# A change to a kernel

A Trainium2 kernel in raw Bass. Each change is traced through the code before it is run; then its result is given, and at the end why.

## The inputs

From the reference program:

~~~python
D_MODEL = 1024
BATCH = 1
SEQ = 512
DEPTH = 1
DEC_BATCH = 8
DEC_SEQ = 1
PAST_LEN = 4096
PAGE_SIZE = 128
HEAD_SIZE = 64
C_RWKV = D_MODEL // 2
N_RWKV_HEADS = C_RWKV // HEAD_SIZE
D_DECAY_LORA = 64
D_ICLR_LORA = 64
D_GATE_LORA = 128
GN_EPS = 64e-5
C_CONV = D_MODEL // 2
CONV_WIDTH = 31
N_MEM = 256
N_XHEADS = 4
XHEAD_DIM = D_MODEL // N_XHEADS
D_FF = -(-8 * D_MODEL // (3 * 256)) * 256
W_RWKV = 3 * C_RWKV + D_DECAY_LORA + D_ICLR_LORA + D_GATE_LORA
W_IN = W_RWKV + 2 * C_CONV + 2 * D_MODEL
NORM_EPS = 1e-6
LN_EPS = 1e-5
kernel_name = "rwkv7_conformer_gated_hybrid_step"
~~~

The reference program's inputs, by name, type and shape:

~~~text
x_prompt: float32 [1, 512, 1024]
x_sample: float32 [8, 1, 1024]
mem_prompt: float32 [1, 256, 1024]
state_rwkv: float32 [1, 8, 8, 64, 64]
state_shift: float32 [1, 8, 1792]
state_conv: float32 [1, 8, 30, 512]
cache_mem_k: float32 [1, 8, 256, 4, 256]
cache_mem_v: float32 [1, 8, 256, 4, 256]
w_in: float32 [1, 1024, 4864]
tshift_mu: float32 [1, 1792]
decay_w0: float32 [1, 512]
decay_w2: float32 [1, 64, 512]
iclr_a0: float32 [1, 512]
iclr_a2: float32 [1, 64, 512]
gate_g2: float32 [1, 128, 512]
k_k: float32 [1, 512]
k_a: float32 [1, 512]
r_k: float32 [1, 8, 64]
lnx_g: float32 [1, 512]
lnx_b: float32 [1, 512]
w_out_rwkv: float32 [1, 512, 1024]
glu_b: float32 [1, 1024]
conv_w: float32 [1, 31, 512]
conv_b: float32 [1, 512]
conv_ln_g: float32 [1, 512]
conv_ln_b: float32 [1, 512]
w_pw: float32 [1, 512, 1024]
b_pw: float32 [1, 1024]
merge_gate_b: float32 [1, 2048]
w_out: float32 [1, 1024, 1024]
g_mix_pre: float32 [1, 1024]
g_mix_post: float32 [1, 1024]
g_mem: float32 [1, 1024]
w_q: float32 [1, 1024, 1024]
w_k: float32 [1, 1024, 1024]
w_v: float32 [1, 1024, 1024]
w_o_x: float32 [1, 1024, 1024]
g_x_pre: float32 [1, 1024]
g_x_post: float32 [1, 1024]
g_ffn_pre: float32 [1, 1024]
g_ffn_post: float32 [1, 1024]
w_gate_up: float32 [1, 1024, 5632]
w_down: float32 [1, 2816, 1024]
~~~

## The kernel

This version passes the check below. Parts that the changes do not touch are left out, as marked.

~~~python
import concourse.bass as bass
from concourse import mybir
F32 = mybir.dt.float32
F32R = mybir.dt.float32r
ALU = mybir.AluOpType
ACT = mybir.ActivationFunctionType
AX = mybir.AxisListType
P = 128
D = 1024
KT = D // P
T = 512
B = 8
# ... lines 13 to 15 left out
NP = C // P
HS = 64
NC = T // HS
W_RWKV = 3 * C + 256
N_SHIFT = W_RWKV // P
# ... lines 21 to 26 stand in the diff
NORM_EPS, LN_EPS, GN_EPS = 1e-6, 1e-5, 64e-5
DECAY = -0.6065306597126334
LN_SCALE = 2.0 ** 30
LN_HALF = 10.397207708399179
VECTORS = [("decay_w0", 4), ("iclr_a0", 4), ("k_k", 4), ("k_a", 4), ("r_k", 4), ("lnx_g", 4), ("lnx_b", 4),
# ... lines 32 to 41 left out
B_O = 86
# ... lines 43 to 46 left out
TOK_S = B + T // 2
TOK = ((slice(0, TOK_S), slice(TOK_S, NT)), (slice(TOK_S, NT), slice(0, TOK_S)), (slice(0, TOK_S), slice(TOK_S, NT)))
TOK_N = ((TOK_S, NT - TOK_S), (NT - TOK_S, TOK_S), (TOK_S, NT - TOK_S))
# ... lines 50 to 86 left out
MIX_AHEAD = 5
# ... lines 88 to 95 left out
def hybrid_step_kernel(nc, A, O):
# ... lines 97 to 99 left out
    q_scratch = nc.dram_tensor("q_scratch", [B, D], F32, kind="Internal").ap()
# ... lines 101 to 125 left out
    h_hi = buf("h_hi", [P, KT, NT], F32R)
    h_lo = buf("h_lo", [P, KT, NT], F32R)
# ... lines 128 to 228 left out
    y_buf = buf("y_buf", [P, KT, NT])
# ... lines 230 to 239 left out
    stat_s = buf("stat_s", [B * XH // 2, 2, 2])
    q_tok = buf("q_tok", [B, D])
    cursor[0] -= 4 * D
    o_rows = buf("o_rows", [P, 2, B // 2 * XHD])
    cursor[0] -= 4 * B // 2 * XHD
    prob_t = buf("prob_t", [P, 2, T])
    assert cursor[0] <= small_base
    cursor[0] = attn_base
    cache = buf("cache", [P, CACHE_SLOTS, D])
    q_bc = buf("q_bc", [P, 2, D])
    cursor[0] = attn_base
    x_tok2 = buf("x_tok2", [P, T // P, D])
    xs_tok2 = buf("xs_tok2", [B, D])
    wy_hi = buf("wy_hi", [P, 2, KT, P], F32R)
    wy_lo = buf("wy_lo", [P, 2, KT, P], F32R)
    assert cursor[0] <= attn_base + 4 * D * 9
# ... lines 256 to 276 left out
    ys_tok = buf("ys_tok", [B, D])
    def y_tok(j):
        return w_raw[:, j].rearrange("p k c -> p (k c)")
    ps = nc.alloc_psum_tensor("ps", [P, 8, 512], F32)
    def sem(name):
        return nc.alloc_semaphore(name)
    w_landed = [sem(f"w_landed{i}") for i in range(RAW_SLOTS)]
    w_hi_ready, w_lo_ready, block_done = sem("w_hi_ready"), sem("w_lo_ready"), sem("block_done")
    out_taken = [sem("out_taken0"), sem("out_taken1")]
# ... lines 286 to 295 left out
    class Norm:
        squares, stats, rsqrt, scaled, hi, lo = (norm_squares, norm_stats, norm_rsqrt, norm_scaled, norm_hi, norm_lo)
# ... lines 298 to 332 left out
    def weights(b):
        if b == B_K:
            return kx_hi[:, :], kx_lo[:, :]
        if B_K < b < B_MIX:
            n = (b - B_K - 1) % 3
            return (sx_hi[:, :], sx_lo[:, :]) if n == 2 else (w_hi[:, n], w_lo[:, n])
        if B_SKEW[0] <= b < B_PLAIN:
            if b < B_O - 2:
                n, slots = (b - B_SKEW[0]) % 6, ((wy_hi, wy_lo), (wx_hi, wx_lo), (w_hi, w_lo))
            elif b < B_O:
                n, slots = b % 2, ((wx_hi, wx_lo),)
            else:
                n, slots = (b - B_O) % 6, ((wx_hi, wx_lo), (w_hi, w_lo), (wz_hi, wz_lo))
            hi, lo = slots[n // 2]
            return hi[:, n % 2], lo[:, n % 2]
        if B_LAST <= b < B_LAST + 4:
            return wh_hi[:, b - B_LAST], wh_lo[:, b - B_LAST]
        return w_hi[:, b % 2], w_lo[:, b % 2]
    def freed(b):
# ... lines 352 to 363 left out
        if B_SKEW[0] <= b < B_PLAIN:
            return b - 5
        if B_LAST <= b < B_LAST + 4:
            return B_DOWN
# ... lines 368 to 373 stand in the diff
    def turned_probs(h):
        if h < XH - 1:
            return prob_t[:, :, :]
        return y_buf[:, 2:4].rearrange("p k n -> p (k n)")[:, 0:2 * T].rearrange("p (m t) -> p m t", m=2)
# ... lines 378 to 380 left out
    def piece(pe, b, h, x_hi, x_lo, ks, x_ready=None, taken=None):
        hi, lo = weights(b)
        t = int(b >= B_O)
        for k in ks:
# ... lines 385 to 390 left out
            for n, (w, x) in enumerate(((hi, x_hi), (hi, x_lo), (lo, x_hi))):
                mm = nc.tensor.matmul(ps[:, 2 * (b % 2) + h, 0:TOK_N[t][h]], w[:, k, :], x[:, k, TOK[t][h]],
                                      start=(k == 0 and n == 0), stop=(k == KT - 1 and n == 2))
        if ks[-1] == KT - 1:
            mm.then_inc(block_done if h else a_done, 1)
    def dense(pe, b, s, x_hi, x_lo, kts=KT, k0=0, x0=0, width=HALF, parts=2, first=True, last=True,
              taken=None, x_ready=None, more=0):
        hi, lo = weights(b)
# ... lines 399 to 401 left out
        for k in range(k0, k0 + kts):
            if x_ready is not None:
                pe.wait_ge(x_ready[0], x_ready[1] + k + 1)
            for n, (w, x) in enumerate(((hi, x_hi), (hi, x_lo), (lo, x_hi))):
# ... lines 406 to 410 left out
        if k0 + kts == block_kts(b):
            mm.then_inc(block_done, 1)
    def wide_rows(slot):
        return slot.rearrange("p k c -> p (k c)").rearrange("p (k c) -> p k c", k=2)
    def dense_values(pe, a, u):
        b = B_V + 4 * a + u
        hi, lo = weights(b)
# ... lines 418 to 420 left out
        for kk in range(2):
            k = 2 * u + kk
            for n, (w, x) in enumerate(((hi, m_hi), (lo, m_hi), (hi, m_lo))):
# ... lines 424 to 426 left out
        mm.then_inc(block_done, 1)
# ... lines 428 to 431 left out
    def split_hi(b, more=0, more4=0):
        nc.scalar.wait_ge(w_landed[b % RAW_SLOTS], 16 * (b // RAW_SLOTS + 1) + 16 * more4)
        if freed(b) is not None:
            nc.scalar.wait_ge(block_done, freed(b) + more)
        kts = block_kts(b)
        nc.scalar.activation(weights(b)[0][:, 0:kts], w_raw[:, b % RAW_SLOTS, 0:kts], ACT.Copy).then_inc(w_hi_ready, 1)
    def square_parts(out, src, first):
        for r in range(2):
            for g in range(4):
                k = 4 * r + g
                nc.tensor.wait_ge(norm_squares, first + k + 1)
                mm = nc.tensor.matmul(out(slice(32 * g, 32 * g + 32)), model_mean[:, 0:32], src(k), start=(r == 0), stop=(r == 1))
        mm.then_inc(norm_stats, 1)
    def keep_parts(n, dst, src):
        nc.scalar.wait_ge(norm_stats, 2 * n - 1)
        nc.scalar.activation(dst, src, ACT.Copy, scale=32.0).then_inc(norm_rsqrt, 1)
    def sum_parts(n, out, src):
        nc.tensor.wait_ge(norm_rsqrt, 2 * n - 1)
        nc.tensor.matmul(out, model_mean[:, :], src, start=True, stop=True).then_inc(norm_stats, 1)
    def log_exp_table():
        nc.scalar.preload_act_table_set("natural_log_exp_and_others")
    def act_rsqrt(norm, out, src, eps_col):
        log_exp_table()
        nc.scalar.wait_ge(norm.stats, 2 * norm.turn + 2)
        link_a(nc.scalar.activation(out, src, ACT.Ln, bias=eps_col))
        nc.scalar.activation(out, out, ACT.Exp, scale=-0.5).then_inc(norm.rsqrt, 1)
    def act_split(norm, src, hi, tiles=KT):
        for k in range(tiles):
            nc.scalar.wait_ge(norm.scaled, norm.tiles + k + 1)
            nc.scalar.activation(hi[:, k], src[:, k], ACT.Copy).then_inc(norm.hi, 1)
    def dve_scale_split(norm, x, scale, gain, tmp, lo, hi, tiles=KT):
        nc.vector.wait_ge(norm.rsqrt, 2 * norm.turn + 2)
        for k in range(tiles + 1):
# ... lines 465 to 467 left out
            if k:
                nc.vector.wait_ge(norm.hi, norm.split + k)
                nc.vector.tensor_tensor(lo[:, k - 1], tmp[:, k - 1], hi[:, k - 1].bitcast(F32), ALU.subtract
                                        ).then_inc(norm.lo, 1)
# ... lines 472 to 478 left out
        return (W_RWKV + C + P * p, W_RWKV + P * p, W_RWKV + 2 * C + 2 * P * p, W_RWKV + 2 * C + 2 * P * p + P,
                P * (p + 1), P * (p + 5), P * (p + 9))[j]
    def weight_view(name):
        return A[name][0].rearrange("(k p) c -> p k c", p=P)
# ... lines 483 to 488 stand in the diff
    f_lo_ready, gn_centred, gn_mean_mm = sem("f_lo_ready"), sem("gn_centred"), sem("gn_mean_mm")
    gn_rsqrt, gn_scaled, gn_squares, gn_var_mm = sem("gn_rsqrt"), sem("gn_scaled"), sem("gn_squares"), sem("gn_var_mm")
    k_tok_ready, k_used, ln_centred, ln_mean = sem("k_tok_ready"), sem("k_used"), sem("ln_centred"), sem("ln_mean")
    ln_rsqrt, ln_squares, ln_var, mem_back = sem("ln_rsqrt"), sem("ln_squares"), sem("ln_var"), sem("mem_back")
    mem_landed, mem_stored, mem_taken, mem_turned = sem("mem_landed"), sem("mem_stored"), sem("mem_taken"), sem("mem_turned")
    merged, mixed_hi, mixed_lo, o_hi = sem("merged"), sem("mixed_hi"), sem("mixed_lo"), sem("o_hi")
    o_lo, o_kept, o_turned, prob_ready = sem("o_lo"), sem("o_kept"), sem("o_turned"), sem("prob_ready")
    prob_s_ready, prob_s_turned, prob_t_ready, prob_turned = sem("prob_s_ready"), sem("prob_s_turned"), sem("prob_t_ready"), sem("prob_turned")
# ... lines 497 to 502 left out
    vec_turned, weighed, win_landed, win_turned = sem("vec_turned"), sem("weighed"), sem("win_landed"), sem("win_turned")
# ... lines 504 to 507 left out
    cache_landed = [sem(f"cache_landed{i}") for i in range(CACHE_SLOTS)]
# ... lines 509 to 516 left out
    with nc.Block() as block:
        @block.sync
        def _(sp):
            def load(b, src, more=0, kts=KT):
                if not (isinstance(b, int) and b < RAW_SLOTS):
                    sp.wait_ge(w_lo_ready, b - RAW_SLOTS + 1 + more)
                sp.dma_start(w_raw[:, b % RAW_SLOTS, 0:kts], src).then_inc(w_landed[b % RAW_SLOTS], 16)
            def load_parameters():
                at = 0
                for name, rows in VECTORS:
                    src = A[name][0]
                    src = src if name == "r_k" else src.rearrange("(r p) -> r p", p=P)
                    src = src.rearrange("(r h) n -> r (h n)", h=2) if name == "r_k" else src
                    sp.dma_start(p_rows[at:at + rows, 1, :], src).then_inc(prm_landed, 16)
# ... lines 531 to 550 left out
            with sp.Fori(0, KT // 4) as i:
                for u in range(4):
                    load(B_GB + u, w_in_v[:, :, bass.ds(i * (4 * P) + (W_RWKV + 2 * C + D + P * u), P)], more=4 * i)
# ... lines 554 to 570 left out
            def load_cache(t):
                name, j = ("cache_mem_k", t) if t < 2 * B else ("cache_mem_v", t - 2 * B)
                if t == 0:
                    sp.wait_ge(x2_turned, 9)
                    sp.wait_ge(mem_stored, 32)
                if t == 9:
# ... lines 577 to 590 stand in the diff
                load_cache(t)
            for m in range(4):
                load(B_O + m, weight_view("w_o_x")[:, :, P * m:P * m + P])
            sp.wait_ge(q_taken, 1)
            sp.dma_start(q_scratch, q_tok[:, :]).then_inc(q_stored, 16)
# ... lines 596 to 601 stand in the diff
                if b == 1:
                    for m in range(4, 6):
                        load(B_O + m, weight_view("w_o_x")[:, :, P * m:P * m + P])
                while t < 4 * B and t - CACHE_SLOTS < 2 * (b - 1):
# ... lines 606 to 612 stand in the diff
            sp.wait_ge(shift_taken, 1)
            sp.dma_start(o_shift_p[0], shift_out[0:1].rearrange("p j n -> p (j n)")).then_inc(state_stored, 16)
            sp.dma_start(o_shift_s[0], shift_out[1:1 + B].rearrange("p j n -> p (j n)")).then_inc(state_stored, 16)
            sp.wait_ge(state_taken, 1)
# ... lines 617 to 638 left out
            for n, (j, d) in enumerate(LAST_ROWS):
                if n % 2 == 0:
                    sp.wait_ge(y_turn_v, 4 + n)
                    cols = slice(D // 2 * d, D // 2 * (d + 1))
# ... lines 643 to 648 left out
        def _(pool):
# ... lines 650 to 653 left out
            for t, v in ((stack_id, 0.0), (head_ones, 1.0), (head_mean, 1.0 / HS),
                         (model_mean, 1.0 / D), (conv_mean, 1.0 / C), (mask_s, 1.0), (mask_t, 1.0)):
                pool.memset(t[:], v).then_inc(consts_made, 1)
            for j, v in enumerate((NORM_EPS, GN_EPS, LN_EPS, LN_HALF)):
# ... lines 658 to 678 left out
            def split_lo(b, more=0):
                pool.wait_ge(w_hi_ready, b + 1 + more)
                kts = block_kts(b)
                hi, lo = weights(b)
                pool.tensor_tensor(lo[:, 0:kts], w_raw[:, b % RAW_SLOTS, 0:kts], hi[:, 0:kts].bitcast(F32),
                                   ALU.subtract).then_inc(w_lo_ready, 1)
            pool.wait_ge(consts_made, N_CONSTS)
            split_lo(0)
            split_lo(1)
            def split_lows(b0, end):
                with pool.Fori(0, (end - b0) // RAW_SLOTS) as i:
                    for u in range(RAW_SLOTS):
                        split_lo(b0 + u, more=RAW_SLOTS * i)
                for b in range(end - (end - b0) % RAW_SLOTS, end):
                    split_lo(b)
            split_lows(2, B_K)
            pool.wait_ge(conv_ready, 1)
            for b in range(B_K, B_K + 3):
                split_lo(b)
            pool.wait_ge(w_lo_ready, B_MIX)
            split_lows(B_MIX, B_OUT)
            split_lo(B_OUT)
            pool.wait_ge(w_lo_ready, B_OUT + 2)
            for b in range(B_OUT + 2, B_O + 3):
                split_lo(b)
            for b in range(B_O + 6, B_UP + 8):
                split_lo(b)
            split_lows(B_UP + 8, B_DOWN - 2)
            for b in range(B_DOWN - 2, N_BLOCKS):
                split_lo(b)
        @block.tensor
        def _(pe):
# ... lines 711 to 732 left out
            def turn_x(h, k):
                if k >= 6:
                    pe.wait_ge(*((n_mix.lo, n_mix.split + k - 5) if h else (x_scaled_v, 2 + k - 5)))
# ... lines 736 to 738 left out
            def first_highs(b, h, x_ready):
                hi = weights(b)[0]
# ... lines 741 to 746 left out
            def first_lows(b, h):
                lo = weights(b)[1]
# ... lines 749 to 752 left out
                mm.then_inc(block_done if h else x_turned, 1)
# ... lines 754 to 799 left out
            def step(p, k):
# ... lines 801 to 883 left out
                elif name == "y":
                    def out(c, h, apart):
                        return ps[fm(h), 5, HS * (c // 2):HS * (c // 2 + 1)] if apart else ps[fm(h), 4, HS * c:HS * (c + 1)]
                    def inner(c, h, m):
                        r, n, apart = rows(h, c % 2, False), c - c % 2 + h, c % 2 != h
# ... lines 889 to 1122 left out
            with pe.Fori(0, KT // 2) as i:
                for u in range(4):
                    b = B_MIX + u
                    dense(pe, b, b % 2, h_hi, h_lo, kts=KT // 2, x0=NP * (u % 2), taken=b // 2 + 2 * i, more=4 * i)
            def half_sum(t, h):
# ... lines 1128 to 1130 left out
                small(ps[:, 6, 0:TOK_N[t][h]], model_mean[:, :], sq_acc[:, TOK[t][h]]).then_inc(post_stats_mm, 1)
            def half_next(t, h):
# ... lines 1133 to 1135 left out
                square_parts(lambda r: ps[r, 7, 0:TOK_N[t][h]], lambda k: y_buf[:, k, TOK[t][h]], KT * (q + 1))
            def half_mean(t, h):
                q = 2 * t + h
                sum_parts(q + 2, ps[:, 7, 0:TOK_N[t][h]], y_buf[:, 0, TOK[t][h]])
# ... lines 1140 to 1155 left out
            def next_a(t, b0, taken):
                for m in range(6):
# ... lines 1158 to 1160 left out
                    if m == 3:
                        piece(pe, b, 0, h_hi, h_lo, range(2), taken=taken(m))
                        half_next(t, 1)
                        piece(pe, b, 0, h_hi, h_lo, range(2, 4))
                        half_mean(t, 1)
                        piece(pe, b, 0, h_hi, h_lo, range(4, KT))
                    else:
                        piece(pe, b, 0, h_hi, h_lo, every, taken=taken(m),
                              x_ready=(norm_lo, KT * (2 * t + 2)) if m == 0 else None)
            def next_b(t, b0):
                for m in range(6):
                    b = b0 + m
                    piece(pe, b, 1, h_hi, h_lo, every, taken=(out_taken[b % 2], b // 2),
                          x_ready=(norm_lo, KT * (2 * t + 3)) if m == 0 else None)
            mixed = (Rows(mx_hi, h_hi), Rows(mx_lo, h_lo))
# ... lines 1176 to 1191 left out
            def query_half(m, ks=range(KT)):
                b = B_Q + m
                piece(pe, b, 1, h_hi, h_lo, ks, taken=(out_taken[b % 2], query_taken(m)),
                      x_ready=(norm_lo, KT * 3) if m == Q_ORDER[0] else None)
            def turn_queries():
                pe.wait_ge(out_taken[0], query_taken(6) + 1)
                pe.wait_ge(out_taken[1], query_taken(7) + 1)
                for k in range(KT):
                    mm = tr(ps[0:B, 6 + k // 4, P * (k % 4):P * (k % 4) + P], y_buf[:, k, 0:B], ident[:, :])
                mm.then_inc(q_turned, 1)
            def scores(h):
# ... lines 1203 to 1206 left out
                for t in range(T // P):
                    for d in range(2):
                        mm = small(ps[:, 4 + 2 * (h % 2) + t // 2, MEM * (t % 2):MEM * (t % 2 + 1)],
                                   y_buf[:, 2 * h + d, B + P * t:B + P * t + P], kt[:, 2 * h + d, :],
                                   start=(d == 0), stop=(d == 1))
                    mm.then_inc(score_mm, 1)
            def turn_probs(h):
                pe.wait_ge(prob_ready, h + 1)
                if h == XH - 1:
                    pe.wait_ge(attn_exp, 4 * XH)
                elif h:
                    pe.wait_ge(prob_t_ready, h)
                for t in range(T // P):
                    for m in range(2):
                        mm = tr(ps[:, (6 if h == XH - 1 else 0) + m, P * t:P * t + P], probs(h)[:, t, P * m:P * m + P], ident[:, :])
                mm.then_inc(prob_turned, 1)
            def weigh(h):
                pe.wait_ge(prob_t_ready, h + 1)
                if h == 1:
                    pe.wait_ge(o_lo, 1)
                if h == 2:
                    pe.wait_ge(attn_exp, 4 * 3)
                for d in range(2):
                    for m in range(2):
                        mm = small(head_banks(h)[:, d], v_tok[:, m, XHD * h + P * d:XHD * h + P * d + P], turned_probs(h)[:, m],
                                   start=(m == 0), stop=(m == 1))
                mm.then_inc(weighed, 1)
            half = B * XH // 2
# ... lines 1235 to 1242 left out
                    mm = tr(ps[:, 7, half * m:half * (m + 1)], prob_s[:, P * m:P * m + P], ident[0:half, 0:half])
                mm.then_inc(prob_s_turned, 1)
            def sample_values(g):
                pe.wait_ge(prob_z_ready, g + 1)
# ... lines 1247 to 1257 stand in the diff
                for b in range(B // 2):
                    for d in range(2):
                        at = XHD * (b % 2) + P * d
                        mm = tr(ps[:, 4 + 2 * g + b // 2, at:at + P], o_rows[:, g, XHD * b + P * d:XHD * b + P * (d + 1)],
# ... lines 1262 to 1265 left out
            for m in range(6, KT):
                b = B_Q + m
                dense(pe, b, b % 2, h_hi, h_lo, taken=query_taken(m))
# ... lines 1269 to 1282 left out
            turn_probs(2)
            turn_probs(3)
            weigh(2)
            weigh(3)
            def o_piece(m, h, ks=every, x_ready=None):
# ... lines 1288 to 1293 stand in the diff
            o_piece(1, 0, ks=range(0, KT - 2))
            pe.wait_ge(o_lo, XH)
            turn_sample_scores(0)
            o_piece(0, 0, ks=range(KT - 2, KT))
            o_piece(1, 0, ks=range(KT - 2, KT))
            o_piece(2, 0)
            turn_sample_probs(0)
            o_piece(3, 0)
            sample_values(0)
            turn_sample_scores(1)
            o_piece(4, 0)
            turn_sample_probs(1)
            o_piece(5, 0, ks=range(0, 3))
            sample_values(1)
# ... lines 1308 to 1315 stand in the diff
            o_piece(1, 1)
            pe.wait_ge(shift_taken, 1)
            for c in range(NP):
                tr(ps[0:TAPS - 1, 4, P * c:P * c + P], glu_last[:, c, :], ident[:, :])
                tr(ps[0:B, 5, P * c:P * c + P], glu_s[:, c, :], ident[:, :])
                mm = tr(ps[0:HS, 6, P * c:P * c + P], s_final[:, c, :], ident[:, :])
            mm.then_inc(state_turned, 1)
            o_piece(6, 0)
            o_piece(7, 0)
            rest_b(1, B_O, lambda: pe.wait_ge(state_taken, 1), h_hi, h_lo)
            next_a(1, B_UP, lambda m: (a_taken, 19 + m) if m < 2 else (up_taken, m // 2) if m % 2 else (a_taken, 20 + m // 2))
            next_b(1, B_UP)
            for b in range(B_UP + 6, B_UP + 8):
                dense(pe, b, b % 2, h_hi, h_lo, taken=b // 2)
            with pe.Fori(0, FT // 2 - 2) as i:
                for u in range(4):
                    b = B_UP + 8 + u
                    dense(pe, b, b % 2, h_hi, h_lo, taken=b // 2 + 2 * i, more=4 * i)
# ... lines 1334 to 1341 left out
            def down_piece(m, j, h):
                b = B_DOWN + 3 * m + j
                hi, lo = weights(b)
# ... lines 1345 to 1348 left out
                for k in range(DOWN_KT[j]):
                    for n, (w, x) in enumerate(((hi, f_hi), (hi, f_lo), (lo, f_hi))):
                        mm = nc.tensor.matmul(ps[:, 2 * (m % 2) + h, 0:TOK_N[2][h]], w[:, k, :], x[:, k0 + k, TOK[2][h]],
                                              start=(j == 0 and k == 0 and n == 0),
                                              stop=(j == 2 and k == DOWN_KT[2] - 1 and n == 2))
                if j == 2:
                    mm.then_inc(block_done if h else a_done, 1)
# ... lines 1356 to 1378 left out
            def turn_branch(k):
                for j in range(2, 4):
                    mm = tr(ps[:, 2 * j + k // 4, P * (k % 4):P * (k % 4) + P], y_buf[:, k, B + P * j:B + P * j + P],
# ... lines 1382 to 1413 left out
        def _(act):
# ... lines 1415 to 1419 left out
            def row_roots(cols):
                link_a(go(x_stat[:, cols], x_stat[:, cols], ACT.Ln, scale=1.0 / D, bias=eps[:, 0:1]))
# ... lines 1422 to 1429 left out
            def scale_rows(t):
                go(x_tok[:, t, D // 2:D], x_tok[:, t, D // 2:D], ACT.Copy, scale=x_stat[:, t:t + 1]).then_inc(x_scaled_a, 1)
            def x_high(h, k):
                act.wait_ge(x_turned, 2 + k if h == 0 else 11 + k if k < 4 else 16 if k == 4 else 13 + k)
                go(h_hi[:, k, 2 * P * h:2 * P * (h + 1)], early_rows(h, k), ACT.Copy, scale=mix_gain[:, k:k + 1]).then_inc(n_mix.hi if h else x_scaled_a, 1)
# ... lines 1435 to 1461 left out
            def tile_out(b, j, tile):
                act.wait_ge(block_done, b + 1)
# ... lines 1464 to 1482 left out
            def gate_out(b, dst, col):
                act.wait_ge(block_done, b + 1)
# ... lines 1485 to 1629 left out
            def key_out(m):
                b = B_K + m
                act.wait_ge(block_done, b + 1)
# ... lines 1633 to 1642 left out
            def value_out(a):
                act.wait_ge(block_done, B_V + 4 * a + 4)
# ... lines 1645 to 1649 left out
            act.wait_ge(n_mem.lo, n_mem.split + KT)
# ... lines 1651 to 1737 left out
            act.wait_ge(block_done, B_OUT)
# ... lines 1739 to 1749 left out
            def branch_piece(t, b, m, h):
                n = piece_no(t, m, h)
                act.wait_ge(*((a_done, 13 + m if t else m - 1) if h == 0 else (block_done, b + 1)))
                if n >= 2:
                    act.wait_ge(post_added, n - 1)
                if h is None:
                    go(two(sq_tmp[:, n % 2]), out_view(b % 2), ACT.Square).then_inc(post_squares, 1)
                    go(two(y_buf[:, m]), out_view(b % 2), ACT.Copy).then_inc(out_taken[b % 2], 1)
                else:
                    go(sq_tmp[:, n % 2, TOK[t][h]], half_view(b, h), ACT.Square).then_inc(post_squares, 1)
                    go(y_buf[:, m, TOK[t][h]], half_view(b, h), ACT.Copy).then_inc(out_taken[b % 2] if h else a_taken, 1)
# ... lines 1761 to 1772 left out
            def next_squares(q, ks):
                for k in ks:
                    act.wait_ge(post_x_ready, KT * q + k + 1)
                    go(y_buf[:, k, TOK[q // 2][q % 2]], x_res[:, k, TOK[q // 2][q % 2]], ACT.Square).then_inc(norm_squares, 1)
            def next_highs(q, ks):
                for k in ks:
                    act.wait_ge(norm_scaled, KT * (q + 1) + k + 1)
                    go(h_hi[:, k, TOK[q // 2][q % 2]], ps[:, 4 + k % 2, 0:TOK_N[q // 2][q % 2]], ACT.Copy).then_inc(norm_hi, 1)
            def query_out(m, h):
                b = B_Q + m
                act.wait_ge(*((a_done, 6 + m + 1) if h == 0 else (block_done, finished(b))))
                if h is None:
                    go(two(y_buf[:, m]), out_view(b % 2), ACT.Copy).then_inc(out_taken[b % 2], 1)
                else:
                    go(y_buf[:, m, TOK[0][h]], half_view(b, h), ACT.Copy).then_inc(out_taken[b % 2] if h else a_taken, 1)
# ... lines 1788 to 1792 left out
            branch_piece(0, B_OUT, 0, None)
            split_hi(B_OUT + 5)
            split_hi(B_OUT + 6)
            branch_piece(0, B_OUT + 1, 1, None)
            split_hi(B_OUT + 7)
            branch_piece(0, B_OUT + 2, 2, 0)
            branch_piece(0, B_OUT + 3, 3, 0)
# ... lines 1800 to 1808 left out
            branch_piece(0, B_OUT + 4, 4, 0)
# ... lines 1810 to 1812 left out
            for m in range(5, KT):
                branch_piece(0, B_OUT + m, m, 0)
            def half_b_beside_norms(t, b0, next_b0):
                half_root(2 * t)
                branch_piece(t, b0 + 2, 2, 1)
# ... lines 1818 to 1820 left out
                branch_piece(t, b0 + 3, 3, 1)
# ... lines 1822 to 1824 left out
                branch_piece(t, b0 + 4, 4, 1)
# ... lines 1826 to 1831 left out
                branch_piece(t, b0 + 5, 5, 1)
# ... lines 1833 to 1835 left out
                branch_piece(t, b0 + 6, 6, 1)
                branch_piece(t, b0 + 7, 7, 1)
# ... lines 1838 to 1856 left out
            def exps(h):
                act.wait_ge(attn_max, h + 1)
                for t in range(T // P):
                    j = 4 * h + t
                    go(probs(h)[:, t], ps[:, 4 + 2 * (h % 2) + t // 2, MEM * (t % 2):MEM * (t % 2 + 1)], ACT.Exp,
                       scale=XHD ** -0.5, bias=stat[:, 0, j:j + 1], accum_out=stat[:, 1, j:j + 1]).then_inc(attn_exp, 1)
            def take_prob_t(h):
                act.wait_ge(prob_turned, h + 1)
                if 0 < h < XH - 1:
                    act.wait_ge(weighed, h)
                go(turned_probs(h), ps[:, 6:8, :] if h == XH - 1 else ps[:, 0:2, :], ACT.Copy).then_inc(prob_t_ready, 1)
            def o_high(h):
                act.wait_ge(weighed, h + 1)
                go(h_hi[:, 2 * h:2 * h + 2, B:NT], head_banks(h), ACT.Copy).then_inc(o_hi, 1)
            def sample_exps(g):
                act.wait_ge(attn_max, XH + g + 1)
                go(prob_s[:, :], ps[0:B * XH // 2, 6, 0:MEM], ACT.Exp, scale=XHD ** -0.5, bias=stat_s[:, g, 0:1],
# ... lines 1874 to 1902 left out
            take_prob_t(2)
            take_prob_t(3)
            o_high(2)
            o_high(3)
# ... lines 1907 to 1914 stand in the diff
            keep_outputs(0)
            sample_exps(1)
            branch_piece(1, B_O + 4, 4, 0)
            keep_outputs(1)
            branch_piece(1, B_O + 5, 5, 0)
# ... lines 1920 to 1923 left out
            ins.then_inc(o_hi, 1)
            branch_piece(1, B_O, 0, 1)
# ... lines 1926 to 1929 left out
            branch_piece(1, B_O + 1, 1, 1)
# ... lines 1931 to 1936 left out
            branch_piece(1, B_O + 6, 6, 0)
            branch_piece(1, B_O + 7, 7, 0)
# ... lines 1939 to 1941 left out
            def gate_piece(j, h):
                b = B_UP + 2 * j
                if h == 0:
# ... lines 1945 to 1947 left out
                    go(silu[:, TOK[1][0]], half_view(b, 0), ACT.Silu).then_inc(a_taken, 1)
                else:
                    if j:
                        act.wait_ge(out_taken[1], B_UP // 2 + j)
                    act.wait_ge(block_done, b + 1)
                    if h:
                        go(silu[:, TOK[1][1]], half_view(b, 1), ACT.Silu).then_inc(out_taken[0], 1)
                    else:
                        go(two(silu[:, :]), out_view(0), ACT.Silu).then_inc(out_taken[0], 1)
            def f_high(j):
                act.wait_ge(out_taken[1], B_UP // 2 + j + 1)
                src = y_buf[:, j] if j < 3 else f_tmp[:, j % 2]
                go(f_hi[:, j], src, ACT.Copy).then_inc(f_hi_ready, 1)
# ... lines 1961 to 1995 left out
            def down_out(m, h):
                n = piece_no(2, m, h)
                s = m % 2
                act.wait_ge(*((a_done, A_DONE + m - KT + 3) if h == 0 else
                              (block_done, B_LAST + m - KT + 3 if h else B_DOWN + 3 * m + 3)))
                act.wait_ge(post_added, n - 1)
                if h is None:
                    act.wait_ge(f_lo_ready, FT)
                    go(two(sq_tmp[:, n % 2]), out_view(s), ACT.Square).then_inc(post_squares, 1)
                    go(two(y_buf[:, m]), out_view(s), ACT.Copy, scale=prm_col("g_ffn_post", m)).then_inc(out_taken[s], 1)
                else:
                    src = ps[:, 2 * s + h, 0:TOK_N[2][h]]
                    go(sq_tmp[:, n % 2, TOK[2][h]], src, ACT.Square).then_inc(post_squares, 1)
                    go(y_buf[:, m, TOK[2][h]], src, ACT.Copy, scale=prm_col("g_ffn_post", m)).then_inc(
# ... lines 2010 to 2039 left out
            for n, (j, d) in enumerate(LAST_ROWS):
# ... lines 2041 to 2045 left out
        def _(dve):
# ... lines 2047 to 2060 left out
            def scale_rows(t):
                ts(x_tok[:, t, 0:D // 2], x_tok[:, t, 0:D // 2], x_stat[:, t:t + 1], None, ALU.mult).then_inc(x_scaled_v, 1)
            def x_low(h, k):
                if h:
                    dve.wait_ge(n_mix.hi, k + 1)
                else:
                    dve.wait_ge(x_scaled_a, 2 + k + 1)
                stt(h_lo[:, k, 2 * P * h:2 * P * (h + 1)], early_rows(h, k), mix_gain[:, k:k + 1],
                    h_hi[:, k, 2 * P * h:2 * P * (h + 1)].bitcast(F32), ALU.mult, ALU.subtract).then_inc(n_mix.lo if h else x_scaled_v, 1)
# ... lines 2070 to 2092 left out
            tt(h_lo[:, :, T:NT], xs_fm[:, :, :], h_hi[:, :, T:NT].bitcast(F32), ALU.subtract).then_inc(cols_taken, 1)
# ... lines 2094 to 2115 left out
            def conv_tap(p, t):
                src, w = glu[:, t:t + T], prm[:, 0, NP * t + p:NP * t + p + 1]
# ... lines 2118 to 2200 left out
            def glu_rows(p):
                b0 = first_block(p)
                dve.wait_ge(block_done, b0 + 2)
# ... lines 2204 to 2294 left out
            def split_lo(b):
                dve.wait_ge(w_hi_ready, b + 1)
                dve.wait_ge(w_lo_ready, b)
                hi, lo = weights(b)
                tt(lo, w_raw[:, b % RAW_SLOTS], hi.bitcast(F32), ALU.subtract).then_inc(w_lo_ready, 1)
# ... lines 2300 to 2304 left out
            def conv_low(c):
                dve.wait_ge(conv_hi, c + 1)
                tt(h_lo[:, c], conv_y[:, c], h_hi[:, c].bitcast(F32), ALU.subtract).then_inc(conv_lo, 1)
            def rwkv_low(j):
                dve.wait_ge(rwkv_hi, j + 1)
                tt(h_lo[:, NP + j], y_fm[:, j], h_hi[:, NP + j].bitcast(F32), ALU.subtract).then_inc(rwkv_lo, 1)
# ... lines 2311 to 2371 left out
            def gated(m):
                taken = B_MIX // 2 + m + 1
                ga, gb = two(gate_a[:, m]), two(gate_b[:, m])
                dve.wait_ge(block_done, B_MIX + 2 * m + 1)
                stt(gb, out_view(0), prm_col("b_pw", m), gb, ALU.add, ALU.mult).then_inc(out_taken[0], 1)
                dve.wait_ge(block_done, B_MIX + 2 * m + 2)
# ... lines 2378 to 2381 left out
            def mixed_low(m, ready):
                dve.wait_ge(mixed_hi, ready)
                hi, lo = (mx_hi, mx_lo) if m < MIX_AHEAD else (h_hi, h_lo)
                tt(lo[:, m, B:NT], gate_b[:, m, 0:T], hi[:, m, B:NT].bitcast(F32), ALU.subtract).then_inc(mixed_lo, 1)
            def mixed_low_s(hi, lo, rows, ready):
                dve.wait_ge(mixed_hi, ready)
                tt(lo[:, rows, 0:B], gate_b[:, rows, T:NT], hi[:, rows, 0:B].bitcast(F32), ALU.subtract).then_inc(mixed_lo, 1)
# ... lines 2389 to 2399 left out
            mixed_low_s(h_hi, h_lo, slice(5, 7), 7)
            mixed_low(5, 8)
            mixed_low(6, 9)
            mixed_low_s(h_hi, h_lo, slice(7, 8), 10)
            mixed_low(7, 11)
            split_lo(B_OUT + 1)
            def piece_add(t, m, h):
                n = piece_no(t, m, h)
                cols = slice(0, NT) if h is None else TOK[t][h]
# ... lines 2409 to 2415 left out
            def half_add(q, ks, gain):
                cols, width = TOK[q // 2][q % 2], TOK_N[q // 2][q % 2]
                if ks[0] == 0:
                    dve.wait_ge(post_rsqrt, q + 1)
                for k0 in ks[::2]:
                    for k in (k0, k0 + 1):
                        if k >= 2:
                            dve.wait_ge(post_x_ready, KT * q + k - 1)
                        if gain is None:
                            ins = tt(ps[:, 4 + k % 2, 0:width], y_buf[:, k, cols], ps[:, 6, 0:width], ALU.mult)
                        else:
                            ins = stt(ps[:, 4 + k % 2, 0:width], y_buf[:, k, cols], prm_col(gain, k), ps[:, 6, 0:width],
# ... lines 2428 to 2433 left out
            def next_split(q, ks, gain):
                cols, width = TOK[q // 2][q % 2], TOK_N[q // 2][q % 2]
# ... lines 2436 to 2438 left out
                for k0 in ks[::2]:
# ... lines 2440 to 2444 left out
                    for k in (k0, k0 + 1):
                        dve.wait_ge(norm_hi, KT * (q + 2) + k + 1)
                        tt(h_lo[:, k, cols], ps[:, 4 + k % 2, 0:width], h_hi[:, k, cols].bitcast(F32),
# ... lines 2448 to 2476 left out
            def head_max(h):
                for t in range(0, T // P, 2):
                    dve.wait_ge(score_mm, 4 * h + t + 2)
                    ins = V.tensor_reduce(stat[:, 0, 4 * h + t:4 * h + t + 2],
                                          ps[:, 4 + 2 * (h % 2) + t // 2, :].rearrange("p (t m) -> p t m", m=MEM),
                                          AX.X, ALU.max, negate=True)
                link_v(ins)
                ts(stat[:, 0, 4 * h:4 * h + 4], stat[:, 0, 4 * h:4 * h + 4], XHD ** -0.5, None, ALU.mult
                   ).then_inc(attn_max, 1)
# ... lines 2486 to 2491 left out
            def o_low(h):
                dve.wait_ge(o_hi, h + 1)
                tt(h_lo[:, 2 * h:2 * h + 2, B:NT], head_banks(h), h_hi[:, 2 * h:2 * h + 2, B:NT].bitcast(F32), ALU.subtract
                   ).then_inc(o_lo, 1)
            def sample_scores(b, ms=range(2)):
                dve.wait_ge(q_landed[b % 2], 16 * (b // 2 + 1))
                for m in ms:
                    t = 2 * b + m
                    dve.wait_ge(cache_landed[t % CACHE_SLOTS], 16 * (t // CACHE_SLOTS + 1))
                    for h in range(XH):
                        keys = cache[:, t % CACHE_SLOTS, XHD * h:XHD * (h + 1)]
                        ins = V.tensor_tensor_reduce(keys, keys, q_bc[:, b % 2, XHD * h:XHD * (h + 1)], 1.0, 0.0,
                                                     ALU.mult, ALU.add, sc[:, m, XH * b + h:XH * b + h + 1])
                    ins.then_inc(k_used, 1)
            half = B * XH // 2
            def sample_max(g):
                dve.wait_ge(sc_turned, g + 1)
                link_v(V.tensor_reduce(stat_s[:, g, 0:1], ps[0:half, 6, 0:MEM], AX.X, ALU.max, negate=True))
                ts(stat_s[:, g, 0:1], stat_s[:, g, 0:1], XHD ** -0.5, None, ALU.mult).then_inc(attn_max, 1)
            def sample_norm(g):
                dve.wait_ge(attn_exp, 4 * XH + g + 1)
# ... lines 2513 to 2518 left out
            head_max(0)
            sample_scores(0)
            head_norm(0)
            sample_scores(1)
            head_max(1)
# ... lines 2524 to 2536 stand in the diff
            sample_scores(5)
            o_low(3)
            split_lo(B_O + 4)
            sample_max(0)
# ... lines 2541 to 2548 left out
            split_lo(B_O + 5)
# ... lines 2550 to 2555 left out
            dve.wait_ge(o_hi, XH + 1)
            turned = ps[:, 4:8, :].rearrange("p n (b d c) -> p (n b) d c", b=2, d=2)
            for d in range(2):
                ins = tt(h_lo[:, d:KT:2, 0:B], turned[:, :, d, ::32].rearrange("p b h -> p h b"),
                         h_hi[:, d:KT:2, 0:B].bitcast(F32), ALU.subtract)
            ins.then_inc(o_lo, 1)
# ... lines 2562 to 2567 left out
            def up_piece(j, h):
# ... lines 2569 to 2572 left out
                else:
                    dve.wait_ge(block_done, b + 1)
                    dve.wait_ge(out_taken[0], B_UP // 2 + j + 1)
                tt(y_buf[:, j, TOK[1][h]], ps[:, 2 + h, 0:TOK_N[1][h]], silu[:, TOK[1][h]], ALU.mult
                   ).then_inc(out_taken[1] if h else up_taken, 1)
            def f_low(j):
                dve.wait_ge(out_taken[1], B_UP // 2 + j + 1)
                dve.wait_ge(f_hi_ready, j + 1)
                tt(f_lo[:, j], y_buf[:, j], f_hi[:, j].bitcast(F32), ALU.subtract).then_inc(f_lo_ready, 1)
# ... lines 2582 to 2591 left out
            def up_block(j, more=0):
                b = B_UP + 2 * j + 1
                dve.wait_ge(block_done, b + 1 + 2 * more)
# ... lines 2595 to 2621 left out
            for n, (j, d) in enumerate(LAST_ROWS):
# ... lines 2623 to 2628 left out
_OUTS = [(1, T, D), (B, 1, D), (1, 1, C // HS, HS, HS), (1, 1, W_RWKV), (1, 1, TAPS - 1, C), (1, 1, MEM, XH, XHD),
         (1, 1, MEM, XH, XHD), (1, B, C // HS, HS, HS), (1, B, W_RWKV), (1, B, TAPS - 1, C)]
def kernel(**inputs):
# ... lines 2632 to 2641 left out
    for i, shape in enumerate(_OUTS):
# ... lines 2643 to 2646 left out
~~~

## The check

Each version is built for the chip and then run in the instruction-level simulator with its race detector on. The run must end, and the outputs must be finite and agree with the reference within bounds. A version can fail by a data race, a semaphore race, a deadlock, NaN or inf, wrong values, a read of memory that it has not written, or a refusal by the build. The simulator fills memory that was never written with NaN and refuses most reads of bytes that still belong to an earlier tile.

## Change 1, to the kernel above

~~~diff
--- before.py
+++ after.py
@@ -21,6 +21,7 @@
 TAPS = 31
 MEM = 256
 CACHE_SLOTS = 11
+APART = (27, 28)
 XH, XHD = 4, D // 4
 FF = 2816
 FT = FF // P
@@ -368,6 +369,12 @@
         if b >= B_LAST + 4:
             return b - 5
         return b - 1
+    def cache_tile(t):
+        if t == APART[0]:
+            return prob_t[:, :, :].rearrange("p m t -> p (m t)")
+        if t == APART[1]:
+            return y_buf[:, 6:8].rearrange("p k n -> p (k n)")[:, 0:D]
+        return cache[:, t % CACHE_SLOTS]
     def probs(h):
         rows = y_buf[:, 2 * h:2 * h + 2].rearrange("p k n -> p (k n)")[:, 0:T // P * MEM]
         return rows.rearrange("p (t m) -> p t m", m=MEM)
@@ -483,6 +490,7 @@
     post_squares, post_added, post_stats_mm = sem("post_squares"), sem("post_added"), sem("post_stats_mm")
     post_rsqrt, post_x_ready = sem("post_rsqrt"), sem("post_x_ready")
     branch_scaled = sem("branch_scaled")
+    apart_landed = sem("apart_landed")
     a_done, a_taken, up_taken = sem("a_done"), sem("a_taken"), sem("up_taken")
     attn_exp, attn_max, conv_hi, conv_lo = sem("attn_exp"), sem("attn_max"), sem("conv_hi"), sem("conv_lo")
     conv_ready, conv_scaled, conv_silu, f_hi_ready = sem("conv_ready"), sem("conv_scaled"), sem("conv_silu"), sem("f_hi_ready")
@@ -577,14 +585,18 @@
                     sp.wait_ge(block_done, B_Q)
                 if t == 5:
                     sp.wait_ge(block_done, finished(B_Q + 1))
-                if t >= CACHE_SLOTS:
+                if t == APART[0]:
+                    sp.wait_ge(weighed, XH - 1)
+                elif t == APART[1]:
+                    sp.wait_ge(prob_turned, XH)
+                elif t >= CACHE_SLOTS:
                     old = t - CACHE_SLOTS
                     if old < 2 * B:
                         sp.wait_ge(k_used, old + 1)
                     else:
                         sp.wait_ge(v_used, old - 2 * B + 1)
                 src = A[name][0][j // 2].rearrange("(m p) h d -> m p (h d)", p=P)[j % 2]
-                sp.dma_start(cache[:, t % CACHE_SLOTS], src).then_inc(cache_landed[t % CACHE_SLOTS], 16)
+                sp.dma_start(cache_tile(t), src).then_inc(apart_landed if t in APART else cache_landed[t % CACHE_SLOTS], 16)
             for m in range(KT):
                 load(B_Q + m, weight_view("w_q")[:, :, P * m:P * m + P])
             for t in (0, 1, 2, 3, 4, 9, 10, 5, 6, 7, 8):
@@ -596,6 +608,9 @@
             sp.wait_ge(q_stored, 16)
             t = CACHE_SLOTS
             for b in range(B):
+                if b == 3:
+                    for apart in APART:
+                        load_cache(apart)
                 if b >= 2:
                     sp.wait_ge(k_used, 2 * (b - 1))
                 sp.dma_start(q_bc[:, b % 2], q_scratch[b].partition_broadcast(P)).then_inc(q_landed[b % 2], 16)
@@ -606,7 +621,8 @@
                     load_cache(t)
                     t += 1
             while t < 4 * B:
-                load_cache(t)
+                if t not in APART:
+                    load_cache(t)
                 t += 1
             for m in range(6, KT):
                 load(B_O + m, weight_view("w_o_x")[:, :, P * m:P * m + P])
@@ -1247,11 +1263,14 @@
                 for b in range(B // 2 * g, B // 2 * (g + 1)):
                     for m in range(2):
                         t = 2 * B + 2 * b + m
-                        pe.wait_ge(cache_landed[t % CACHE_SLOTS], 16 * (t // CACHE_SLOTS + 1))
+                        if t in APART:
+                            pe.wait_ge(apart_landed, 32)
+                        else:
+                            pe.wait_ge(cache_landed[t % CACHE_SLOTS], 16 * (t // CACHE_SLOTS + 1))
                         for h in range(XH):
                             mm = small(ps[32 * h:32 * h + 1, 4 + b // 2, XHD * (b % 2):XHD * (b % 2 + 1)],
                                        prob_c[:, m, XH * b + h:XH * b + h + 1],
-                                       cache[:, t % CACHE_SLOTS, XHD * h:XHD * (h + 1)], start=(m == 0), stop=(m == 1))
+                                       cache_tile(t)[:, XHD * h:XHD * (h + 1)], start=(m == 0), stop=(m == 1))
                         mm.then_inc(v_used, 1)
             def turn_outputs(g):
                 pe.wait_ge(o_kept, g + 1)
@@ -1288,6 +1307,17 @@
                 b = B_O + m
                 taken = (out_taken[b % 2], b // 2) if h else (a_taken, 11 + m) if m >= 2 else None
                 piece(pe, b, h, h_hi, h_lo, ks, taken=taken)
+            def first_o_piece():
+                hi, lo = weights(B_O)
+                out = ps[:, 2 * (B_O % 2) + 1, 0:TOK_N[1][1]]
+                pe.wait_ge(out_taken[B_O % 2], B_O // 2)
+                for k in range(KT):
+                    for n, w in enumerate((hi, lo)):
+                        nc.tensor.matmul(out, w[:, k, :], h_hi[:, k, TOK[1][1]], start=(k == 0 and n == 0), stop=False)
+                pe.wait_ge(o_lo, XH + 1)
+                for k in range(KT):
+                    mm = nc.tensor.matmul(out, hi[:, k, :], h_lo[:, k, TOK[1][1]], start=False, stop=(k == KT - 1))
+                mm.then_inc(block_done, 1)
             for h in range(XH - 1):
                 pe.wait_ge(o_lo, h + 1)
                 o_piece(0, 0, ks=range(2 * h, 2 * h + 2))
@@ -1308,8 +1338,8 @@
             turn_outputs(0)
             o_piece(5, 0, ks=range(3, KT))
             turn_outputs(1)
-            pe.wait_ge(o_lo, XH + 1)
-            o_piece(0, 1)
+            pe.wait_ge(o_hi, XH + 1)
+            first_o_piece()
             for j in range(N_SHIFT):
                 mm = tr(ps[0:1 + B, 4 + j // 4, P * (j % 4):P * (j % 4) + P], p_last[:, j, :], ident[:, :])
             mm.then_inc(state_turned, 1)
@@ -1907,8 +1937,8 @@
             act.wait_ge(mem_stored, 32)
             split_hi(B_O + 4)
             split_hi(B_O + 5)
+            branch_piece(1, B_O, 0, 0)
             sample_exps(0)
-            branch_piece(1, B_O, 0, 0)
             branch_piece(1, B_O + 1, 1, 0)
             branch_piece(1, B_O + 2, 2, 0)
             branch_piece(1, B_O + 3, 3, 0)
@@ -2524,13 +2554,13 @@
             sample_scores(2)
             head_norm(1)
             head_max(2)
-            split_lo(B_O + 3)
             o_low(0)
+            head_max(3)
             head_norm(2)
-            head_max(3)
             sample_scores(3, (0,))
             head_norm(3)
             o_low(1)
+            split_lo(B_O + 3)
             sample_scores(3, (1,))
             sample_scores(4)
             o_low(2)
~~~

### Trace

**Step 1. The hunks in order.**
- `APART = (27, 28)`: two cache tile indices are set apart.
- `cache_tile(t)`: tile 27 goes to `prob_t`, tile 28 to `y_buf[:, 6:8]`, the rest to the `cache` slots.
- New semaphore `apart_landed`.
- `load_cache`: tile 27 waits `weighed` at 3, tile 28 waits `prob_turned` at 4; both increment `apart_landed`.
- SP loop: at `b == 3` both apart tiles are loaded before that trip's `q_bc` DMA. The tail loop skips them.
- `sample_values`: `apart_landed` 32 is waited for, and the operand comes from `cache_tile(t)`.
- `first_o_piece` replaces `o_piece(0, 1)`; it starts on `o_hi` and does its low part after `o_lo`.
- ACT: `branch_piece(1, B_O, 0, 0)` moves before `sample_exps(0)`.
- DVE: `split_lo(B_O + 3)` moves later, and `head_max(3)` moves before `head_norm(2)`.

**Step 2. Slot accounting.** 27 % 11 = 5 and 28 % 11 = 6. Slot 5 holds tiles 5, 16, 27; slot 6 holds 6, 17, 28. The next would be 38 and 39, which do not exist. The slot semaphores therefore lose only their last increment, and only tiles 27 and 28 needed it. In the SP loop `t - CACHE_SLOTS < 2 * (b - 1)` allows, at b = 7, t - 11 < 12, so t reaches at most 22 there. The tail starts at 23, and neither apart tile is loaded twice. Two DMAs give `apart_landed` 32, and PE waits for the full 32, so no partial count is relied on.

**Step 3. Shapes and overlaid bytes.** `prob_t` is [P, 2, 512] fp32, which is 1024 elements per row = D. `y_buf[:, 6:8]` has 2 × 520 elements, cut to 1024. Both fit. After `o_rows` (8192 bytes) the cursor steps back 4 * 8 // 2 * 256 = 4096 bytes, so `prob_t` lies on `o_rows[:, 1]`. Can `keep_outputs(1)` overwrite tile 27 too early? It takes the results of `sample_values(1)`, whose matmuls read tile 27 (b = 5, m = 1) first. Its body is left out, but the data it keeps exist only after those reads. As for tile 28, `branch_piece(1, B_O + 6, 6, 0)` writes `y_buf[:, 6]` after `a_done` reaches 19, from `o_piece(6, 0)`, which stands after `sample_values(1)` on PE; MATMULs complete in program order by the Trainium skill's TensorE page. That use closes.

**Step 4. The waits before the two apart DMAs.** `prob_t` is read by `weigh(0)` to `weigh(2)`; head 3 uses `y_buf[:, 2:4]`, so `weighed` 3 is the right release. `y_buf[:, 6:8]` is `probs(3)`, last read by `turn_probs(3)`, so `prob_turned` 4 is right for the memory. The remaining question is whether SP can stand on these waits at b = 3.

**Step 5. SP by trips.**
- b = 0: `q_bc[:, 0]`, `q_landed[0]` = 16.
- b = 1: `q_bc[:, 1]`, `q_landed[1]` = 16; then two weight loads.
- b = 2: waits `k_used` 2, then `q_bc[:, 0]`, `q_landed[0]` = 32; tiles 11 and 12.
- b = 3: first `load_cache(27)`: `sp.wait_ge(weighed, XH - 1)`, that is 3. Then `load_cache(28)`: `sp.wait_ge(prob_turned, XH)`, that is 4. Only after both comes the DMA of `q_bc[:, 1]`, which takes `q_landed[1]` to 32.

So `q_landed[1]` cannot pass 16 before `weighed` is 3 and `prob_turned` is 4. No other printed line increments it.

**Step 6. Who makes those counts.** On PE the order is `turn_probs(2)`, `turn_probs(3)`, `weigh(2)`, `weigh(3)`. `weighed` 3 comes from `weigh(2)`, and `prob_turned` 4 from `turn_probs(3)`. PE therefore has to finish `turn_probs(3)` for either. That function begins with `pe.wait_ge(prob_ready, h + 1)`, which is `prob_ready` at 4, and then `attn_exp` at 16. The second is within reach: `head_max(3)` now stands early on DVE, and `exps(3)` follows it.

**Step 7. Who makes `prob_ready` 4.** The probabilities of head 3 are made ready by `head_norm(3)` on DVE. Its body is in left-out lines; its place among the DVE steps, between the exponentials and the turning of the probabilities, makes it the producer, and no printed line of another engine increments `prob_ready`. The new DVE order is `head_max(2)`, `o_low(0)`, `head_max(3)`, `head_norm(2)`, `sample_scores(3, (0,))`, `head_norm(3)`. So `head_norm(3)` stands behind `sample_scores(3, (0,))`.

**Step 8. What `sample_scores(3, (0,))` waits for.** Its first line is `dve.wait_ge(q_landed[b % 2], 16 * (b // 2 + 1))`; with b = 3 it needs `q_landed[1]` at 32. By Step 5 that DMA has not been issued. The ring is:
- DVE at `sample_scores(3, (0,))` waits for `q_bc` of b = 3.
- SP waits for `weighed` 3 before it can issue that DMA.
- PE waits in `turn_probs(3)` for `prob_ready` 4, ahead of `weigh(2)`.
- `prob_ready` 4 is behind DVE's wait.

VectorE's queue is strict FIFO by the skill's PSUM page, and the waits block their own instruction streams, so none of the three can step over. Could `weigh(2)` be reached otherwise? It is placed after `turn_probs(3)` in the same PE stream. Could `head_norm(2)` be enough? It gives `prob_ready` 3, which releases `turn_probs(2)` only. The cycle does not depend on timing.

**Step 9. The old code at the same place.** The old SP loop had no wait on `weighed` or `prob_turned`, and its b = 3 trip needed `k_used` 4, from `sample_scores(0)` and `(1)`. That made the half step before `head_norm(3)` harmless; the new block alone ties it to PE's `turn_probs(3)` and `weigh(2)`.

**Step 10. Remaining places.** In `first_o_piece`, B_O = 86 is even, so the output is bank 1, `start` is set only on the first matmul, and the low part adds to the same columns. `h_hi` sample columns are not inside `TOK[1][1]` = `slice(0, 264)`'s exclusion: they are inside it, and `o_hi` at XH + 1 covers them; token columns rest on the earlier `o_lo` waits at XH. `block_done` gets one increment, as before. `branch_piece(1, B_O, 0, 0)` needs `a_done` 13 from `o_piece(0, 0, ks=range(KT - 2, KT))`, which PE issues before `turn_sample_probs(0)`, so moving it before `sample_exps(0)` adds no ring in the printed lines. For `split_lo(B_O + 3)` the later weight loads come behind the moved call, and the loads at b = 1 already had to pass without it.

**Step 11. Weighing.** The ring of Step 8 is met on every schedule and comes before the first use of either apart tile. Nothing else found comes earlier. The one link not printed is the increment inside `head_norm`. The forecast is a deadlock: SP, PE and DVE should stop with `q_landed[1]` at 16, `weighed` at most 2 and `prob_ready` at 3.

Verdict before the run: it deadlocks (chance of passing: 4 in 100).

### Result

The version deadlocked.

~~~text
DeadlockException: Deadlock detected!
simulate(): machine quiescent with 18 timeline(s) still parked — deadlock:
  core 0 I-10140: parked on SemWait { wait: SyncWait { sync_type: semaphore, id: 203, ant_name: Some("prob_turned"), wait_mode: sem_ge_imm, wait_value: Some(4), wait_reg: None }, receive_overhead_ns: 8 }
  core 0 I-12057: parked on SemWait { wait: SyncWait { sync_type: semaphore, id: 255, ant_name: Some("q_landed1"), wait_mode: sem_ge_imm, wait_value: Some(32), wait_reg: None }, receive_overhead_ns: 11 }
  core 0 I-466: parked on SemWait { wait: SyncWait { sync_type: semaphore, id: 226, ant_name: Some("weighed"), wait_mode: sem_ge_imm, wait_value: Some(3), wait_reg: None }, receive_overhead_ns: 0 }
  core 0 I-7122: parked on SemWait { wait: SyncWait { sync_type: semaphore, id: 199, ant_name: Some("prob_ready"), wait_mode: sem_ge_imm, wait_value: Some(4), wait_reg: None }, receive_overhead_ns: 12 }
  core 0 I-841: parked on SemWait { wait: SyncWait { sync_type: semaphore, id: 104, ant_name: Some("w_hi_ready"), wait_mode: sem_ge_imm, wait_value: Some(93), wait_reg: None }, receive_overhead_ns: 35 }
[cut]
~~~

## Trying a fix

Step 8's ring: SP holds at `weighed` 3, VectorE at `q_landed1` 32, PE at `prob_ready` 4; `prob_turned` 4 is ACT in `take_prob_t(3)`, `w_hi_ready` 93 Pool's `split_lo(92)`. The list is cut. The b = 3 broadcast must precede the apart loads; one trip later suffices.

~~~diff
--- before.py
+++ after.py
@@ -609,5 +609,5 @@
             t = CACHE_SLOTS
             for b in range(B):
-                if b == 3:
+                if b == 4:
                     for apart in APART:
                         load_cache(apart)
~~~

With `b == 4`, the DMA that takes `q_landed[1]` to 32 is issued before SP waits on `weighed`. `head_norm(3)`, `turn_probs(3)` and `weigh(2)` can then run; none needs the b = 4 broadcast, first used by `sample_scores(4)`, which stands after `head_norm(3)`. Tiles 13 and 14 need only `k_used` 4. Both apart loads are still issued once, and the tail skips them. The remaining risk is an overlap or wait in left-out lines, such as `keep_outputs`, that the deadlock hid. Chance of passing: 83 in 100.

The patched version passed the check.

The run confirms that the ring was the only fault the check finds; the patched version was not run on a chip. The patch cures it and keeps every hunk, but issues both apart loads one trip later, behind tiles 13 and 14. "must precede the apart loads" is too strong: calling `head_norm(3)` before `sample_scores(3, (0,))` would also open the ring, provided that its body, which is not printed, does not need the b = 3 broadcast.

## Why change 1 failed

A wait in an in-order issuing stream holds back every later DMA of that stream, so no producer of its count may need one of them before it raises the count, directly or through another engine's wait. The rule comes from the code's order of waits. Before the change, SP's loop had no wait on `weighed` or `prob_turned`.

A chip would hang too (not run): these waits are an unsatisfiable set, as the Trainium skill's debugging page describes.

The trace in hindsight. The forecast was right, by the real cause. Steps 5 to 8 decided it: SP at b = 3, then PE's order, then DVE's.

Step 7 rested on the unprinted body of `head_norm`; the parked `prob_ready` 4 fits it. Step 10's "the loads at b = 1 already had to pass without it" holds although `RAW_SLOTS` is not printed: in the old order too `split_lo(B_O + 3)` stood behind `sample_scores(2)`, which needs `q_landed[0]` 32 from the DMA of b = 2, and SP issues that DMA after those loads. The patched version keeps the later place, along with `first_o_piece`, the moved `branch_piece` and the overlays of Step 3, and the check finds no second fault there.

To carry over. When a load with a new wait is put into an in-order DMA issuing stream, list the DMAs queued behind it and check that no producer of the awaited count needs one of them first, directly or through another engine's wait.
